# Hybrid transformer step: attention, feed-forward and recurrent layers with adaptive modulation

A Trainium2 kernel in raw Bass, and a series of changes to it. Each change is traced through the code, then its result is given.

The sync engine streams weight tiles into four `raw` slots. The scalar engine writes the high part of each half tile to `w_hi` and raises hi_ready; the vector engine subtracts it from `raw`, writes the remainder to `w_lo` and raises lo_ready; the tensor engine multiplies with both and raises half_used. Sweeps such as att_in, att_out, ff1, ff2 and rec_in share this pipeline, and modulation tiles placed among their weight tiles accumulate in `ps[4]`, get a bias and are reduced through `sel`. Attention runs over four head groups: the tensor engine transposes and scores them, the scalar and vector engines compute the softmax, and the results return through PSUM banks. Every cross-engine order is an explicit semaphore count.

## The inputs

The reference program's inputs, by name, type and shape:

~~~text
x_prompt: float32 [1, 128, 2048]
x_sample: float32 [1, 128, 2048]
c: float32 [1, 2048]
cache_a_k: float32 [1, 1, 128, 8, 128]
cache_a_v: float32 [1, 1, 128, 8, 128]
cache_b_k: float32 [1, 1, 128, 2, 128]
cache_b_v: float32 [1, 1, 128, 2, 128]
state_rg_fwd: float32 [1, 1, 2048]
state_rg_bwd: float32 [1, 1, 2048]
c_ctx: float32 [2048]
w_ada: float32 [2, 2048, 12288]
b_ada: float32 [2, 12288]
g_pre_mix: float32 [2, 2048]
g_post_mix: float32 [2, 2048]
g_pre_ffn: float32 [2, 2048]
g_post_ffn: float32 [2, 2048]
w_att_in: float32 [1, 2048, 4608]
w_att_out: float32 [1, 2048, 2048]
sink_b: float32 [1, 2, 4]
rpb_a: float32 [1, 8, 15, 31]
w_rec_in: float32 [1, 2048, 4096]
conv_w: float32 [1, 4, 2048]
conv_b: float32 [1, 2048]
w_rg_a: float32 [1, 2, 16, 128, 128]
b_rg_a: float32 [1, 2, 2048]
w_rg_x: float32 [1, 2, 16, 128, 128]
b_rg_x: float32 [1, 2, 2048]
rg_lambda: float32 [1, 2, 2048]
w_rec_out: float32 [1, 2048, 2048]
w_ff1: float32 [2, 2048, 8192]
w_ff2: float32 [2, 8192, 2048]
~~~

## The kernel

This version passes the check below. Parts that the changes do not touch are left out, as marked.

~~~python
import concourse.bass as bass
from concourse import mybir
from contextlib import ExitStack
D = 2048
T = 128
NG = 2
P = 128
KC = D // P
FF = 4 * D
HD = 128
NA = 8
NKV = 2
QKV_W = 3 * NA * HD + NA * HD + 2 * NKV * HD
QA0, KA0, VA0, QB0, KB0, VB0 = 0, 1024, 2048, 3072, 4096, 4352
GRID_W = 64
RPB_ROWS, RPB_COLS = 15, 31
EPS = 1e-6
SCALE = float(HD) ** -0.5
BLK = 512
QKV_BLOCKS = QKV_W // BLK
TILE = 4
NRAW = 4
NSPLIT = 4
GELU_C = 0.7978845608028654
# ... lines 25 to 64 left out
def hybrid_step(nc, A, out):
    fp32 = mybir.dt.float32
    fp32r = mybir.dt.float32r
    ALU = mybir.AluOpType
    ACT = mybir.ActivationFunctionType
    AX = mybir.AxisListType.X
    def tiles_of(w):
        return w.rearrange("(t c p) n -> t p c n", c=TILE, p=P)
    W = {
# ... lines 74 to 79 left out
    S = {s.name: s for s in plan(W)}
# ... lines 81 to 84 left out
    with ctx:
        def sb(name, shape, dt=fp32):
            return ctx.enter_context(nc.sbuf_tensor(name, shape, dt))
        def sem(name):
            return ctx.enter_context(nc.semaphore(name))
# ... lines 90 to 95 left out
        R = sb("R", [P, 16384])
# ... lines 97 to 154 left out
        ps = [ctx.enter_context(nc.psum_tensor(f"bank{i}", [P, BLK], fp32)) for i in range(8)]
        raw_landed = [sem(f"raw_landed{i}") for i in range(NRAW)]
        hi_ready = sem("hi_ready")
        lo_ready = sem("lo_ready")
        half_used = sem("half_used")
        ada_used = sem("ada_used")
        g0_done = sem("g0_done")
        chunk_done = sem("chunk_done")
        out_read_act = sem("out_read_act")
        out_read_dve = sem("out_read_dve")
        lo_copied = sem("lo_copied")
        chunk_read = sem("chunk_read")
        hidden_ready = sem("hidden_ready")
        bias_landed = sem("bias_landed")
        gain_landed = sem("gain_landed")
        ada_row = sem("ada_row")
        ada_small = sem("ada_small")
        ada_fin = sem("ada_fin")
        x_landed = sem("x_landed")
        id_landed = sem("id_landed")
        const_landed = sem("const_landed")
        vec_a_landed = sem("vec_a_landed")
        vec_r_landed = sem("vec_r_landed")
        cache_landed = sem("cache_landed")
        rpb_landed = sem("rpb_landed")
        rg_landed = [sem("rg_landed0"), sem("rg_landed1")]
        stored = sem("stored")
        cleared = sem("cleared")
        dve_step = sem("dve_step")
        vec_turned = sem("vec_turned")
        vec_ready = sem("vec_ready")
        cond_tanh = sem("cond_tanh")
        cond_ready = sem("cond_ready")
        lam_abs = sem("lam_abs")
        lam_exp = sem("lam_exp")
        rg_ready = sem("rg_ready")
        x_ready = sem("x_ready")
        ssq_ready = sem("ssq_ready")
        mean_ready = sem("mean_ready")
        rstd_ready = sem("rstd_ready")
        diag_ready = sem("diag_ready")
        turned = sem("turned")
        mod_ready = sem("mod_ready")
        mod_hi = sem("mod_hi")
# ... lines 199 to 226 left out
        gelu_tanh = sem("gelu_tanh")
        gelu_ready = sem("gelu_ready")
        y_ready = sem("y_ready")
        y_hi = sem("y_hi")
        y_split = sem("y_split")
        states_turned = sem("states_turned")
        state_rows_ready = sem("state_rows_ready")
        block = ctx.enter_context(nc.Block())
        def first(it):
            return isinstance(it, int) and it == 0
        RG_GATES_AT, RG_TANHS_AT, RG_DRIVE_AT, RG_SCAN_AT = (0, 2, 3, 5), (2, 3, 5, 7), (3, 4, 6, 7), (0, 1, 3, 5)
        NORM_BANKS = (6, 7, 5)
        PROB_BANKS = ((0, 1, 2), (0, 1, 2), (0, 1, 2), (5, 6, 7))
        NORM_BEFORE = ("att_in_a", "ff1_0", "rec_in_a", "ff1_1")
        NORM_ADA = {0: 8, 1: 20, 2: 28, 3: 44}
        def heads_of(i):
            if i < 2:
                return True, QA0 + i * BLK, KA0 + i * BLK, VA0 + i * BLK, 4 * i, 4
            return False, QB0 + (i - 2) * BLK, KB0 + (i - 2) * HD, VB0 + (i - 2) * HD, NA + i - 2, 1
        def stream(s, it, p):
            return p % NRAW, 16 * (s.pos0 // NRAW + it * (len(s.order) // NRAW) + p // NRAW + 1)
        def released(s, it, p):
            if p >= NRAW:
                at, upto = (s, it), p - NRAW + 1
            elif first(it):
                k = sweeps.index(s)
                if k == 0:
# ... lines 254 to 262 left out
        def iterations(eng, s, body, before):
            body(s, 0, before)
            if s.n == 2:
                body(s, 1, (s, 0))
            elif s.n > 2:
                with eng.Fori(1, s.n) as it:
                    body(s, it, (s, it - 1))
            return s, s.n - 1
        class Steps:
            def __init__(self, eng, sem):
                self.eng, self.sem, self.n, self.ahead = eng, sem, 0, 0
            def __call__(self, ins):
                self.n += 1
                ins.then_inc(self.sem, 1)
                self.eng.wait_ge(self.sem, self.n + self.ahead)
        @block.sync
        def _(sp):
            def tiles(s, it, before):
                m = a = 0
                for p, kind in enumerate(s.order):
# ... lines 283 to 286 left out
                    else:
                        layer, col0 = s.ada_at
                        w, col = W_ada[layer][a], (col0 + it) * BLK
                        a += 1
                    if not isinstance(it, int):
                        col = sp.snap(col)
                    free = released(s, it, p)
                    if free:
                        sp.wait_ge(*free)
                    sp.dma_start(raw[:, p % NRAW, :, :], w[:, :, bass.ds(col, BLK)]).then_inc(raw_landed[p % NRAW], 16)
            sp.dma_start(stage[0:96, 0, :], A["vectors"][0:96, :]).then_inc(vec_a_landed, 16)
            sp.dma_start(ident[:, :], A["ident"]).then_inc(id_landed, 16)
            sp.dma_start(sel[:, :], A["sel"]).then_inc(id_landed, 16)
            for s in sweeps:
                iterations(sp, s, tiles, None)
        @block.gpsimd
        def _(pool):
            def ada_loads(s, it, before):
                b = s.ada0 + it
                layer, col = s.ada_at
                if not isinstance(b, int) or b > 0:
                    pool.wait_ge(ada_row, b)
                src = A["b_ada"][layer:layer + 1, bass.ds((col + it) * BLK, BLK)]
                pool.dma_start(bias_rows[0:NG, :], src.broadcast_to([NG, BLK])).then_inc(bias_landed, 16)
                if s.ada == "gate":
                    name = "g_post_ffn" if col >= 20 else "g_post_mix"
                    pool.wait_ge(ada_fin, b)
                    src = A[name][layer:layer + 1, bass.ds(it * BLK, BLK)]
                    pool.dma_start(gain_rows[:, :], src.broadcast_to([P, BLK])).then_inc(gain_landed, 16)
            def rsqrt(n):
                pool.wait_ge(mean_ready, n)
                nc.gpsimd.tensor_tensor(rstd, mean, half_neg, ALU.pow).then_inc(rstd_ready, 1)
            pool.wait_ge(cleared, 1)
            pool.dma_start(stage[0:112, 1, :], A["vectors"][96:208, :]).then_inc(vec_r_landed, 16)
            pool.dma_start(stage[0:96, 2, :], A["vectors"][208:304, :]).then_inc(vec_r_landed, 16)
            pool.dma_start(x[:, 0, :], A["x_prompt"][0]).then_inc(x_landed, 16)
# ... lines 323 to 326 left out
            pool.dma_start(rope_sin[:, :], A["rope_sin"]).then_inc(const_landed, 16)
            pool.dma_start(sink, A["sink_b"].rearrange("a k g -> a (k g)").broadcast_to([P, 8])).then_inc(const_landed, 16)
            def load_rpb(quad):
                for r in range(2):
                    for rk in range(2):
                        at = 4 * quad * RPB_ROWS * RPB_COLS + (rk - r + 7) * RPB_COLS - 48
                        src = bass.AP(tensor=A["rpb_a"].tensor, offset=at,
                                      ap=[[1, GRID_W], [RPB_ROWS * RPB_COLS, 4], [1, GRID_W]])
                        pool.dma_start(rpb[GRID_W * r:GRID_W * (r + 1), :, GRID_W * rk:GRID_W * (rk + 1)], src)\
                            .then_inc(rpb_landed, 16)
# ... lines 337 to 347 left out
            for a, c0, c1 in (("new_a_k", KA0, VA0), ("new_a_v", VA0, QB0), ("new_b_k", KB0, VB0),
                              ("new_b_v", VB0, QKV_W)):
                pool.dma_start(out[a][0, 0].rearrange("t h d -> t (h d)"), qkv[:, 0, c0:c1]).then_inc(stored, 16)
            pool.wait_ge(bias_used, 1)
            load_rpb(1)
# ... lines 353 to 361 left out
            def rg_loads(s, it, before):
                for j in range(4):
                    if not (first(it) and j < 2):
                        pool.wait_ge(gates_done, 4 * it + j - 1)
                    for k, name in enumerate(("w_rg_a", "w_rg_x")):
                        src = A[name][0, :, bass.ds(4 * it + j, 1), :, :].rearrange("d o k j -> k d (o j)")
                        pool.dma_start(w_rg[:, j % 2, 2 * k:2 * k + 2, :], src).then_inc(rg_landed[j % 2], 16)
                ada_loads(s, it, before)
            pool.wait_ge(xt_ready, 3 * KC // 2)
# ... lines 371 to 386 left out
        def _(pe):
            def ada_tile(s, it, p, a):
# ... lines 389 to 393 left out
                for j in range(TILE):
                    mm = nc.tensor.matmul(ps[4][32 * j:32 * j + 32, :], cond[:, TILE * a + j, :],
                                          raw[:, slot, j, :], start=(a == 0), stop=(a == TILE - 1))
                mm.then_inc(ada_used, 1)
            def ada_end(s, it):
                b = s.ada0 + it
                pe.wait_ge(ada_row, b + 1)
                if not (isinstance(b, int) and b == 0):
                    pe.wait_ge(ada_fin, b)
                if s.name == "rec_in_a" and isinstance(it, int) and it == s.n - 1:
                    pe.wait_ge(gates_read, 4)
                if s.ada == "cols":
                    for m in range(BLK // P):
                        mm = nc.tensor.matmul(ps[5][:, NG * m:NG * m + NG], ada_rows[:, m * P:(m + 1) * P],
                                              sel[:, :], start=True, stop=True)
                else:
                    for g in range(NG):
                        mm = nc.tensor.matmul(ps[5 + g][:, :], sel[:, g:g + 1].broadcast_to([P, P]),
                                              ada_rows[:, :], start=True, stop=True)
                mm.then_inc(ada_small, 1)
            def token_half(s, h, g, hh, begin, end):
                for k in range(2):
# ... lines 416 to 423 left out
            def feature_half(s, h, m, hh, begin, end):
                for k in range(2):
                    c = (2 * hh + k) % KC
                    nc.tensor.matmul(ps[m][:, :], w_hi[:, h, k, m * P:(m + 1) * P], xt[:, c, :],
                                     start=(begin and k == 0), stop=False)
                    mm = nc.tensor.matmul(ps[m][:, 0:NG * T], w_lo[:, h, k, m * P:(m + 1) * P],
                                          xt[:, c, 0:NG * T], start=False, stop=(end and k == 1))
                return mm
            def rg_gates(it, j):
# ... lines 433 to 435 left out
                if not (first(it) and j == 0):
                    pe.wait_ge(gates_read, n)
                if not first(it) and j == 0:
                    pe.wait_ge(ada_fin, S["rec_in_b"].ada0)
                for k in range(4):
                    at = (k % 2) * NG * T
                    mm = nc.tensor.matmul(ps[6 + k // 2][:, at:at + NG * T], w_rg[:, j % 2, k, :],
                                          xc[:, bass.ds(n, 1), :, :].rearrange("p o g t -> p (o g) t"), start=True, stop=True)
                mm.then_inc(gates_done, 1)
            def body(s, it, before):
                lanes = NG if s.mode == "token" else BLK // P
                m = a = 0
                for p, kind in enumerate(s.order):
                    if kind == "A":
                        ada_tile(s, it, p, a)
                        a += 1
                        if s.mode is None and a == 1 and before and before[0].ada:
                            ada_end(*before)
                        continue
                    b, t = divmod(m, s.tiles)
                    blk = it * s.blocks + b
                    for q in range(2):
                        hh = 2 * t + q
                        h = 2 * m + q
                        n = s.half0 + it * s.halves + h
                        if first(it) and s.name == "att_out_a" and hh == 2:
                            att_values(3)
                        if first(it) and b == 0 and s.name in NORM_BEFORE and hh + 3 < KC // 2:
                            turn_normed(NORM_BEFORE.index(s.name), hh + 3, hh + 4)
                        if first(it) and b == 0 and s.xt_ready is not None:
                            s_, base, per = s.xt_ready
                            pe.wait_ge(s_, base + hh // per + 1)
                        if s.out == "gr" and hh in RG_GATES_AT:
                            rg_gates(it, RG_GATES_AT.index(hh))
                        pe.wait_ge(lo_ready, n + 1)
                        if t == s.tiles - 1:
                            continue
                        for lane in range(lanes):
                            if hh == 0:
                                bank_free(s, blk, lane)
                            if s.mode == "token":
                                mm = token_half(s, h % NSPLIT, lane, hh, hh == 0, False)
                            else:
                                mm = feature_half(s, h % NSPLIT, lane, hh, hh == 0, False)
                        mm.then_inc(half_used, 1)
                    if t == s.tiles - 1:
                        for lane in range(lanes):
                            for q in range(2):
                                hh, h = 2 * t + q, 2 * m + q
                                if s.mode == "token":
                                    mm = token_half(s, h % NSPLIT, lane, hh, False, q == 1)
                                else:
                                    mm = feature_half(s, h % NSPLIT, lane, hh, False, q == 1)
                                if lane == lanes - 1:
                                    mm.then_inc(half_used, 1)
                                elif q == 1:
                                    mm.then_inc(g0_done if s.mode == "token" else chunk_done, 1)
                    m += 1
                    if m == (3 if s.out == "gr" else 2) and before and before[0].ada and before[0].skew:
# ... lines 495 to 512 left out
            def turn_normed(n, j0, j1):
                pe.wait_ge(diag_ready, n + 1)
                for j in range(j0, j1):
                    if j == 2:
                        pe.wait_ge(ada_fin, NORM_ADA[n])
                    if j >= 3:
                        pe.wait_ge(mod_ready, n * KC // 2 + j - 2)
                    for c in range(2):
                        for g in range(NG):
                            at = (c * NG + g) * T
                            mm = nc.tensor.matmul(ps[NORM_BANKS[j % 3]][:, at:at + T], x[:, g, (2 * j + c) * P:(2 * j + c + 1) * P],
                                                  diag[:, g, :], start=True, stop=True)
                    mm.then_inc(turned, 1)
            def att_turn(i):
                near, q0, k0, _, h0, nk = heads_of(i)
                if i == 0:
                    pe.wait_ge(out_read_act, NG * QKV_BLOCKS)
                    pe.wait_ge(cache_landed, 16 * 4)
                    pe.wait_ge(const_landed, 16 * 5)
                if i >= 2:
                    pe.wait_ge(heads_ready, i - 1)
                    pe.wait_ge(roped, 3)
                if i in (1, 2):
                    pe.wait_ge(bias_used, i)
                for g in range(NG):
                    for j in range(4):
                        nc.tensor.transpose(ps[g][:, j * T:(j + 1) * T], qkv[:, g, q0 + j * HD:q0 + (j + 1) * HD], ident[:, :])
                for j in range(nk):
                    for g in range(NG):
                        o = ps[2 + g][:, j * T:(j + 1) * T]
                        nc.tensor.transpose(o, qkv[:, g, k0 + j * HD:k0 + (j + 1) * HD], ident[:, :])
                    mm = nc.tensor.transpose(ps[4][:, j * T:(j + 1) * T], ctx_k[:, h0 + j, :], ident[:, :])
                mm.then_inc(qk_turned, 1)
            def att_scores(i):
                near = heads_of(i)[0]
                pe.wait_ge(qk_copied_act, i + 1)
                pe.wait_ge(qk_copied_dve, i + 1)
                for j in range(4):
                    kj = j if near else 0
                    for bank, g, keys in ((5, 0, k_t[:, 0, kj, :]), (6, 1, k_t[:, 1, kj, :]), (7, 1, ck_t[:, kj, :])):
                        mm = nc.tensor.matmul(ps[bank][:, j * T:(j + 1) * T], q_t[:, g, j, :], keys, start=True, stop=True)
                if near:
                    pe.wait_ge(rpb_landed, 16 * 4 * (i + 1))
                    mm = nc.tensor.matmul(ps[4][:, :], flip[:, :], rpb[:, :, :], start=True, stop=True)
                mm.then_inc(scores_done, 1)
            def att_values(i):
                _, q0, _, v0, h0, nk = heads_of(i)
                own_p, own_s, context = (ps[b] for b in PROB_BANKS[i])
                pe.wait_ge(probs_ready, i + 1)
                for j in range(4):
                    nc.tensor.transpose(own_p[:, j * T:(j + 1) * T], prob_p[:, j, :], ident[:, :])
                    nc.tensor.transpose(own_s[:, j * T:(j + 1) * T], prob_s[:, j, 0:T], ident[:, :])
                    mm = nc.tensor.transpose(context[:, j * T:(j + 1) * T], prob_s[:, j, T:2 * T], ident[:, :])
                mm.then_inc(probs_turned, 1)
                pe.wait_ge(probs_copied_act, i + 1)
                pe.wait_ge(probs_copied_dve, i + 1)
                for j in range(nk):
                    n = 4 * T // nk
                    cols = slice(j * n, (j + 1) * n)
                    keys = slice(q0 + j * n, q0 + (j + 1) * n)
                    vj = slice(v0 + j * HD, v0 + (j + 1) * HD)
                    nc.tensor.matmul(ps[3][:, cols], qkv[:, 0, vj], qkv[:, 0, keys], start=True, stop=True)
                    nc.tensor.matmul(ps[2][:, cols], qkv[:, 1, vj], qkv[:, 1, keys], start=True, stop=False)
                    mm = nc.tensor.matmul(ps[2][:, cols], ctx_v[:, h0 + j, :],
                                          pc_t[:, j * (4 // nk):(j + 1) * (4 // nk), :], start=False, stop=True)
                mm.then_inc(pv_done, 1)
            for s in sweeps:
                s.xt_ready = None
            S["att_in_a"].xt_ready = (xt_ready, 0, 1)
            S["att_out_a"].xt_ready = (heads_ready, 0, 2)
            S["ff1_0"].xt_ready = (xt_ready, KC // 2, 1)
            S["rec_in_a"].xt_ready = (xt_ready, 2 * KC // 2, 1)
# ... lines 585 to 587 left out
            pe.wait_ge(id_landed, 32)
            nc.tensor.transpose(ps[5][:, 0:96], stage[0:96, 0, :], ident[0:96, 0:96]).then_inc(vec_turned, 1)
            pe.wait_ge(vec_r_landed, 32)
            nc.tensor.transpose(ps[6][:, 0:112], stage[0:112, 1, :], ident[0:112, 0:112])
            nc.tensor.transpose(ps[6][:, 112:208], stage[0:96, 2, :], ident[0:96, 0:96]).then_inc(vec_turned, 1)
            pe.wait_ge(vec_ready, 2)
            pe.wait_ge(cond_ready, 1)
            last = iterations(pe, S["ada0"], body, None)
            ada_end(*last)
            turn_normed(0, 0, 3)
            last = iterations(pe, S["att_in_a"], body, None)
            last = iterations(pe, S["att_in_b"], body, last)
            ada_end(*last)
            att_turn(0)
            att_scores(0)
            for i in range(3):
                att_turn(i + 1)
                att_scores(i + 1)
                att_values(i)
            last = iterations(pe, S["att_out_a"], body, None)
            last = iterations(pe, S["att_out_b"], body, last)
            turn_normed(1, 0, 3)
            last = iterations(pe, S["ff1_0"], body, None)
            last = iterations(pe, S["ff2_0"], body, last)
            turn_normed(2, 0, 3)
            last = iterations(pe, S["rec_in_a"], body, None)
            last = iterations(pe, S["rec_in_b"], body, last)
            ada_end(*last)
            last = iterations(pe, S["rec_out"], body, None)
            pe.wait_ge(scanned, KC)
            nc.tensor.matmul(ps[6][0:2 * KC, 0:P], states, ident[:, :], start=True, stop=True).then_inc(states_turned, 1)
            ada_end(*last)
            pe.wait_ge(state_rows_ready, 1)
# ... lines 621 to 624 left out
        def _(act):
            def split(s, it, h):
# ... lines 627 to 640 left out
                nc.scalar.activation(w_hi[:, h % NSPLIT, :, :], raw[:, slot, 2 * q:2 * q + 2, :], ACT.Copy)\
                    .then_inc(hi_ready, 1)
            def split_early(name, h0, h1):
                for h in range(h0, h1):
                    split(S[name], 0, h)
            def out_ready(s, blk, g):
                if g == 0:
                    act.wait_ge(g0_done, s.token0 + blk + 1)
                else:
                    act.wait_ge(half_used, s.half0 + (blk + 1) * 2 * s.tiles)
# ... lines 651 to 687 left out
            def rg_roots(it):
                act.wait_ge(gates_read, 4 * it + 4)
                flat = root.rearrange("p c d n -> p (c d n)")
                nc.scalar.activation(flat, flat, ACT.Sqrt).then_inc(roots_ready, 1)
            def gelu_squares(blk):
                act.wait_ge(chunk_read, 4 * (S["rec_in_b"].feature0 + blk) + 4)
                if first(blk):
                    act.wait_ge(conv_ready, KC)
                else:
                    act.wait_ge(y_ready, blk)
                nc.scalar.activation(gel, gr[:, bass.ds(4 * blk, 4), :], ACT.Square,
                                     scale=(0.044715 * GELU_C) ** 0.5).then_inc(gelu_square, 1)
            def gelu_tanhs(blk):
                act.wait_ge(gelu_arg, blk + 1)
                nc.scalar.activation(gel, gel, ACT.Tanh).then_inc(gelu_tanh, 1)
# ... lines 703 to 724 left out
            def flush(last):
                s, it = last
                blk = it * s.blocks + s.blocks - 1
                if s.mode == "token":
                    for g in range(NG):
                        token_out(s, blk, g)
                else:
                    for m in range(4):
                        feature_out(s, blk, m)
# ... lines 734 to 742 left out
            def norm(n, ahead, h0):
                for j in range(KC // 2):
                    if j >= h0:
                        split_early(ahead, j, j + 1)
                    act.wait_ge(mod_ready, n * KC // 2 + j + 1)
                    nc.scalar.activation(xt[:, 2 * j:2 * j + 2, 0:NG * T],
                                         h_mod[:, j % 2].rearrange("p c g t -> p c (g t)"), ACT.Copy).then_inc(mod_hi, 1)
            def att_copy_qk(i):
                n = heads_of(i)[5] * T
                act.wait_ge(qk_turned, i + 1)
                nc.scalar.activation(q_t[:, 0].rearrange("p h t -> p (h t)"), ps[0][:, :], ACT.Copy)
                nc.scalar.activation(k_t[:, 0].rearrange("p h t -> p (h t)")[:, 0:n], ps[2][:, 0:n], ACT.Copy)\
                    .then_inc(qk_copied_act, 1)
            def att_scale(i):
                act.wait_ge(scores_done, i + 1)
                nc.scalar.activation(prob_s[:, :, T:2 * T], ps[7][:, :].rearrange("p (h t) -> p h t", h=4), ACT.Copy, scale=SCALE)
                if i >= 2:
                    nc.scalar.activation(prob_s[:, :, 0:T], ps[6][:, :].rearrange("p (h t) -> p h t", h=4), ACT.Copy, scale=SCALE)
                nc.scalar.activation(prob_p.rearrange("p h t -> p (h t)"), ps[5][:, :], ACT.Copy, scale=SCALE).then_inc(scores_scaled, 1)
            def att_exp(i):
                act.wait_ge(max_ready, i + 1)
                if i >= 2:
                    nc.scalar.activation(sink_e, sink_e, ACT.Exp)
                for g, pr in ((0, prob_p), (1, prob_s)):
                    for j in range(4):
                        e = nc.scalar.activation(pr[:, j, :], pr[:, j, :], ACT.Exp, bias=mx[:, g, j:j + 1],
                                                 accum_out=den[:, g, j:j + 1])
                e.then_inc(exp_done, 1)
            def att_copy_probs(i):
                q0 = heads_of(i)[1]
                act.wait_ge(probs_turned, i + 1)
                nc.scalar.activation(qkv[:, 0, q0:q0 + BLK], ps[PROB_BANKS[i][0]][:, :], ACT.Copy).then_inc(probs_copied_act, 1)
            def att_heads(i):
                act.wait_ge(pv_done, i + 1)
                for g in range(NG):
                    e = nc.scalar.activation(xt[:, 4 * i:4 * i + 4, g * T:(g + 1) * T],
                                             ps[3 - g][:, :].rearrange("p (h t) -> p h t", h=4), ACT.Copy)
                e.then_inc(heads_hi, 1)
            steps = Steps(act, act_step)
            hidden0 = {"ff2_0": 0, "ff2_1": 4 * FF // BLK}
            act.wait_ge(vec_ready, 1)
            nc.scalar.activation(silu_t[:, 0, :], vec_a[:, 0:2 * KC], ACT.Tanh, scale=0.5).then_inc(cond_tanh, 1)
            act.wait_ge(lam_abs, 1)
            nc.scalar.activation(lam_t[:, 1, :], lam_t[:, 0, :], ACT.Exp, scale=-1.0).then_inc(lam_exp, 1)
            squares_of_x(0)
            split_early("att_in_a", 0, 1)
            norm(0, "att_in_a", 1)
            last = iterations(act, S["att_in_a"], body, None)
            last = iterations(act, S["att_in_b"], body, last)
            split_early("att_out_a", 0, 2)
            flush(last)
            att_copy_qk(0)
            split_early("att_out_a", 2, 4)
            att_scale(0)
            att_exp(0)
            att_copy_qk(1)
            for i in range(4):
                att_copy_probs(i)
                if i < 3:
                    att_scale(i + 1)
                att_heads(i)
                if i < 3:
                    att_exp(i + 1)
                if i < 2:
                    att_copy_qk(i + 2)
            last = iterations(act, S["att_out_a"], body, None)
            last = iterations(act, S["att_out_b"], body, last)
            split_early("ff1_0", 0, 2)
            flush(last)
            split_early("ff1_0", 2, 4)
            squares_of_x(1)
            norm(1, "ff1_0", 4)
            last = iterations(act, S["ff1_0"], body, None)
            last = iterations(act, S["ff2_0"], body, last)
            split_early("rec_in_a", 0, 2)
            flush(last)
            split_early("rec_in_a", 2, 4)
# ... lines 820 to 845 left out
        def _(dve):
            steps = Steps(dve, dve_step)
            V = nc.vector
            def split(s, it, h):
# ... lines 850 to 857 left out
                V.tensor_tensor(w_lo[:, h % NSPLIT, :, :], raw[:, slot, 2 * q:2 * q + 2, :],
                                w_hi[:, h % NSPLIT, :, :].bitcast(fp32), ALU.subtract).then_inc(lo_ready, 1)
            def split_early(name, h0, h1):
                for h in range(h0, h1):
                    split(S[name], 0, h)
            def token_out(s, blk, g):
                if s.out == "op":
                    dve.wait_ge(out_read_act, NG * (s.token0 + blk) + g + 1)
                    dst = gate[:, g, bass.ds((s.col0 + blk) * BLK, BLK)]
                    V.tensor_tensor(dst, ps[g][:, :], dst, ALU.mult).then_inc(out_read_dve, 1)
# ... lines 868 to 878 left out
            def ada_rows_out(s, it):
                b = s.ada0 + it
                dve.wait_ge(ada_used, TILE * (b + 1))
                dve.wait_ge(bias_landed, 16 * (b + 1))
                if not (isinstance(b, int) and b == 0):
                    dve.wait_ge(ada_small, b)
                V.tensor_tensor(ada_rows[:, :], ps[4][:, :], bias_rows[:, :], ALU.add).then_inc(ada_row, 1)
            def ada_store(s, it):
                b = s.ada0 + it
                dve.wait_ge(ada_small, b + 1)
                if s.ada == "cols":
                    base = s.ada_at[1] - (12 if s.ada_at[1] >= 12 else 0)
                    flat = ada_cols[:, :, :, :].rearrange("p a c g -> p (a c g)")
                    V.tensor_copy(flat[:, bass.ds((base + it) * 4 * NG, 4 * NG)], ps[5][:, 0:4 * NG]).then_inc(ada_fin, 1)
                else:
                    dve.wait_ge(gain_landed, 16 * (s.gate0 + it + 1))
                    for g in range(NG):
                        e = V.tensor_tensor(gate[:, g, bass.ds(it * BLK, BLK)], ps[5 + g][:, :], gain_rows[:, :], ALU.mult)
                    e.then_inc(ada_fin, 1)
# ... lines 898 to 937 left out
            def gate_of(s, blk):
                return {"att_out_a": 12, "att_out_b": 12, "ff2_0": S["ff2_0"].ada0 + blk + 1,
                        "rec_out": S["rec_in_a"].ada0 + 4, "ff2_1": S["ff2_1"].ada0 + blk + 1}[s.name]
            def flush(last):
                s, it = last
                blk = it * s.blocks + s.blocks - 1
                if s.mode == "token":
                    if s.out == "op":
                        dve.wait_ge(ada_fin, gate_of(s, blk))
                    for g in range(NG):
                        token_out(s, blk, g)
                else:
                    for m in range(4):
                        feature_out(s, blk, m)
            def mean_of(sums, b):
                steps(V.tensor_reduce(mean, sums, AX, ALU.add))
                V.tensor_scalar(mean, mean, 1.0 / D, EPS, ALU.mult, ALU.add).then_inc(mean_ready, 1)
# ... lines 955 to 965 left out
            def norm_scale(n, ahead, h):
                dve.wait_ge(ssq_ready, 4 * (n + 1))
                mean_of(ssq_x, 2)
                split_early(ahead, h, h + 1)
                dve.wait_ge(rstd_ready, 2 * n + 1)
                for g in range(NG):
                    e = V.tensor_scalar(diag[:, g, :], ident[:, :], rstd[:, g:g + 1], None, ALU.mult)
                e.then_inc(diag_ready, 1)
# ... lines 974 to 978 left out
                def rest(j):
                    dve.wait_ge(mod_hi, n * KC // 2 + j + 1)
                    V.tensor_tensor(xt[:, 2 * j:2 * j + 2, NG * T:2 * NG * T],
                                    h_mod[:, j % 2].rearrange("p c g t -> p c (g t)"),
                                    xt[:, 2 * j:2 * j + 2, 0:NG * T].bitcast(fp32), ALU.subtract).then_inc(xt_ready, 1)
# ... lines 984 to 999 left out
            def rope():
                for n, (c0, c1) in enumerate(((QB0, QB0 + BLK), (QB0 + BLK, KB0), (KB0, VB0))):
                    h = (c1 - c0) // HD
                    qk = qkv[:, 1, c0:c1].rearrange("p (h a f) -> p h a f", h=h, a=2)
                    x1, x2 = qk[:, :, :, 0:32], qk[:, :, :, 32:64]
                    cos = rope_cos[:, :].rearrange("p (a f) -> p a f", a=2).unsqueeze(1).broadcast_to([P, h, 2, 32])
                    sin = rope_sin[:, :].rearrange("p (a f) -> p a f", a=2).unsqueeze(1).broadcast_to([P, h, 2, 32])
                    V.tensor_tensor(rope_a[:, 0:h], x2, sin, ALU.mult)
                    steps(V.tensor_tensor(rope_b[:, 0:h], x1, sin, ALU.mult))
                    V.tensor_tensor(x1, x1, cos, ALU.mult)
                    steps(V.tensor_tensor(x2, x2, cos, ALU.mult))
                    V.tensor_tensor(x1, x1, rope_a[:, 0:h], ALU.subtract)
                    V.tensor_tensor(x2, x2, rope_b[:, 0:h], ALU.add).then_inc(roped, 1)
                    dve.wait_ge(roped, n + 1)
            def att_copy_qk(i):
                n = heads_of(i)[5] * T
                dve.wait_ge(qk_turned, i + 1)
                V.tensor_copy(q_t[:, 1].rearrange("p h t -> p (h t)"), ps[1][:, :])
                V.tensor_copy(k_t[:, 1].rearrange("p h t -> p (h t)")[:, 0:n], ps[3][:, 0:n])
                V.tensor_copy(ck_t.rearrange("p h t -> p (h t)")[:, 0:n], ps[4][:, 0:n]).then_inc(qk_copied_dve, 1)
            def att_max(i):
                near = i < 2
                dve.wait_ge(scores_done, i + 1)
                if near:
                    steps(V.tensor_tensor(rpb[:, :, :], ps[4][:, :].rearrange("p (h t) -> p h t", h=4),
                                          window[:, :].unsqueeze(1).broadcast_to([P, 4, T]), ALU.add))
                    V.scalar_tensor_tensor(out=prob_s[:, :, 0:T], in0=ps[6][:, :].rearrange("p (h t) -> p h t", h=4),
                                           scalar=SCALE, in1=rpb[:, :, :], op0=ALU.mult, op1=ALU.add).then_inc(bias_used, 1)
                    dve.wait_ge(bias_used, i + 1)
                dve.wait_ge(scores_scaled, i + 1)
                V.tensor_reduce(mx[:, 0, :], prob_p, AX, ALU.max)
                steps(V.tensor_reduce(mx[:, 1, :], prob_s, AX, ALU.max))
                if not near:
                    sinks = sink[:, 4 * (i - 2):4 * (i - 1)].unsqueeze(1).broadcast_to([P, NG, 4])
                    steps(V.tensor_tensor(mx, mx, sinks, ALU.max))
                    steps(V.tensor_tensor(sink_e, sinks, mx, ALU.subtract))
                V.tensor_scalar(mx, mx, -1.0, None, ALU.mult).then_inc(max_ready, 1)
            def att_norm(i):
                dve.wait_ge(exp_done, i + 1)
                if i >= 2:
                    steps(V.tensor_tensor(den, den, sink_e, ALU.add))
                steps(V.reciprocal(den, den))
                V.tensor_tensor(prob_p, prob_p, den[:, 0, :].unsqueeze(2).broadcast_to([P, 4, T]), ALU.mult)
                V.tensor_tensor(prob_s, prob_s, den[:, 1, :].unsqueeze(2).broadcast_to([P, 4, 2 * T]), ALU.mult)\
                    .then_inc(probs_ready, 1)
            def att_copy_probs(i):
                q0 = heads_of(i)[1]
                dve.wait_ge(probs_turned, i + 1)
                V.tensor_copy(qkv[:, 1, q0:q0 + BLK], ps[PROB_BANKS[i][1]][:, :])
                V.tensor_copy(pc_t.rearrange("p h t -> p (h t)"), ps[PROB_BANKS[i][2]][:, :]).then_inc(probs_copied_dve, 1)
            def att_heads(i):
                dve.wait_ge(heads_hi, i + 1)
                for g in range(NG):
                    e = V.tensor_tensor(xt[:, 4 * i:4 * i + 4, (NG + g) * T:(NG + g + 1) * T],
                                        ps[3 - g][:, :].rearrange("p (h t) -> p h t", h=4),
                                        xt[:, 4 * i:4 * i + 4, g * T:(g + 1) * T].bitcast(fp32), ALU.subtract)
                e.then_inc(heads_ready, 1)
            def decay_rates():
                lam = vec_r[:, LAM:LAM + 2 * KC]
                L = [lam_t[:, a, :] for a in range(6)]
                V.tensor_scalar(vec_r[:, B_A:B_A + 4 * KC], vec_r[:, B_A:B_A + 4 * KC], 0.5, None, ALU.mult)
                V.scalar_tensor_tensor(out=L[0], in0=lam, scalar=-1.0, in1=lam, op0=ALU.mult, op1=ALU.max)\
# ... lines 1062 to 1077 left out
                def param(base, m):
                    return vec_r[:, bass.ds(base + 4 * blk + m, 1)]
                def wait_taps(k):
                    dve.wait_ge(conv_step, 3 * blk + k)
# ... lines 1082 to 1125 left out
            def gelu_arguments(blk):
                dve.wait_ge(gelu_square, blk + 1)
                V.scalar_tensor_tensor(out=gel, in0=gel, scalar=GELU_C, in1=gr[:, bass.ds(4 * blk, 4), :],
                                       op0=ALU.add, op1=ALU.mult).then_inc(gelu_arg, 1)
# ... lines 1130 to 1151 left out
            V.tensor_copy(vec_r[:, :], ps[6][:, 0:208]).then_inc(vec_ready, 1)
            dve.wait_ge(vec_ready, 2)
            decay_rates()
            last = iterations(dve, S["ada0"], body, None)
            norm_scale(0, "att_in_a", 0)
            ada_store(*last)
            norm(0, 2 * KC, "att_in_a", 1)
            last = iterations(dve, S["att_in_a"], body, None)
            last = iterations(dve, S["att_in_b"], body, last)
            split_early("att_out_a", 0, 2)
            flush(last)
            ada_rows_out(*last)
            ada_store(*last)
            att_copy_qk(0)
            rope()
            att_max(0)
            att_copy_qk(1)
            split_early("att_out_a", 2, 3)
            att_norm(0)
            for i in range(4):
                att_copy_probs(i)
                if i < 3:
                    att_max(i + 1)
                att_heads(i)
                if i < 2:
                    att_copy_qk(i + 2)
                if i == 2:
                    split_early("att_out_a", 3, 4)
                if i < 3:
                    att_norm(i + 1)
            last = iterations(dve, S["att_out_a"], body, None)
            last = iterations(dve, S["att_out_b"], body, last)
            split_early("ff1_0", 0, 2)
            flush(last)
            residual(1, "ff1_0")
            norm_scale(1, "ff1_0", 3)
            norm(1, 4 * KC, "ff1_0", 4)
            last = iterations(dve, S["ff1_0"], body, None)
            last = iterations(dve, S["ff2_0"], body, last)
            split_early("rec_in_a", 0, 2)
            flush(last)
            residual(2, "rec_in_a")
# ... lines 1194 to 1196 left out
            last = iterations(dve, S["rec_in_b"], body, last)
            split_early("rec_out", 0, 2)
            flush(last)
            ada_rows_out(*last)
            split_early("rec_out", 2, 4)
            gelu_arguments(3)
            ada_store(*last)
# ... lines 1204 to 1228 left out
_OUTS = [("y_prompt", (1, T, D)), ("y_sample", (1, T, D)),
# ... lines 1230 to 1232 left out
_WHOLE = ["x_prompt", "x_sample", "cache_a_k", "cache_a_v", "cache_b_k", "cache_b_v", "w_ada", "b_ada",
# ... lines 1234 to 1251 left out
def kernel(**inputs):
# ... lines 1253 to 1263 left out
    for name, a in host.items():
        arrays[f"in_{name}"] = a
        A[name] = nc.dram_tensor(f"in_{name}", a.shape, mybir.dt.from_np(a.dtype), kind="ExternalInput").ap()
    for name, shape in _OUTS:
        out[name] = nc.dram_tensor(f"out_{name}", shape, mybir.dt.float32, kind="ExternalOutput").ap()
# ... lines 1269 to 1272 left out
~~~

## The check

Each version is built for the chip and then run in the instruction-level simulator with its race detector on. The run must end, and the outputs must be finite and agree with the reference within bounds. A version can fail by a data race (a PSUM bank conflict among them), a semaphore race, a deadlock, NaN or inf, wrong values, a read of memory that it has not written, or a refusal by the build. The simulator fills memory that was never written with NaN and refuses most reads of bytes that still belong to an earlier tile.

## Change 1, to the kernel above

~~~diff
--- before.py
+++ after.py
@@ -1161,7 +1161,9 @@
             split_early("att_out_a", 0, 2)
             flush(last)
             ada_rows_out(*last)
+            split_early("att_out_a", 2, 3)
             ada_store(*last)
+            split_early("att_out_a", 3, 4)
             att_copy_qk(0)
             rope()
             att_max(0)
~~~

The change adds two split_early calls on the vector engine, for halves 2 and 3 of att_out_a, around ada_store, and leaves the later calls in place. Two things are to be checked: whether lo_ready rises exactly once for each half that the tensor engine consumes, and whether hi_ready for halves 2 and 3 can be reached without waiting on later vector work.

Each vector split ends in `.then_inc(lo_ready, 1)` on the instruction that reads `raw`. Counted from the start of att_out_a, halves 0 and 1 bring lo_ready to 2, and the two new calls bring 3 and 4. The calls after `att_copy_qk(1)` and under `if i == 2:` split halves 2 and 3 again and bring 5 and 6. The lines of `released` that name its count are left out, but these reads raise no other count, so a release that counts them takes 4 to mean that the slot of halves 2 and 3 may be refilled. The second pass over half 3 stands behind `att_heads(2)`, and no count holds the sync engine's load for it: the load overwrites `raw` under that read. The surplus also lets `pe.wait_ge(lo_ready, n + 1)` pass early from half 4 on, but that lies behind att_values(3), whose probs_ready comes after the second pass.

The scalar engine splits halves 2 and 3 after `att_copy_qk(0)`, which needs qk_turned 1. `att_turn(0)` stands behind `ada_end(*last)`, which needs ada_row from `ada_rows_out(*last)`, ahead of both new calls. hi_ready therefore needs no later vector work.

Verdict: it fails with a data race.

Result: the version failed with a data race.

~~~text
RaceCondition: Single-core race (core 0)
WRITE(raw) without proper synchronization with prior op READ(raw) which is DVE instruction #261, but this WRITE is only synchronized with DVE instructions through #253. The current op is SDMA packets on HWDGE queue of SP (qSPDynamicHW) engines 0,1,2,3,4,5,6,7,8,9,10,11,12,13,14,15 (#113 on engine 0).
Prior Instruction I-10895 : DVE TensorTensor wait:S[hi_ready]>=76 out=[dt.float32r@w_lo_set+3072:[[4096, 128], [1, 1024]]] in=[dt.float32@raw_set+5120:[[8192, 128], [1, 1024]], dt.float32@w_hi_set+3072:[[4096, 128], [1, 1024]]] op=AluOpType.subtract  update:S[lo_ready]++1
[cut]
~~~

## Change 2, to the kernel above

~~~diff
--- before.py
+++ after.py
@@ -600,9 +600,10 @@
             ada_end(*last)
             att_turn(0)
             att_scores(0)
-            for i in range(3):
-                att_turn(i + 1)
-                att_scores(i + 1)
+            for i in range(4):
+                if i < 3:
+                    att_turn(i + 1)
+                    att_scores(i + 1)
                 att_values(i)
             last = iterations(pe, S["att_out_a"], body, None)
             last = iterations(pe, S["att_out_b"], body, last)
~~~

The change extends the tensor engine's attention loop to a fourth pass that calls att_values(3), while the call in att_out_a stays. Two things are to be checked: whether ps[2] and ps[3] are left unwritten while att_heads(3) reads them, and whether probs_turned and pv_done rise once for each index that their waiters count.

In the fourth pass att_values(3) writes `ps[3]` and `ps[2]` and raises pv_done to 4. The scalar engine's `att_heads(3)` reads both as `ps[3 - g]` and raises heads_hi to 4; only then does the vector engine's `att_heads(3)` read them. The tensor engine meanwhile enters att_out_a. At hh 0 and 1 it waits for heads_ready 1, from `base + hh // per + 1` with per 2, and at hh 2 it calls att_values(3) before that wait. The call needs probs_ready, probs_copied_act and probs_copied_dve at 4. All three stand there already, and the vector engine raises its two before it reads bank 3. The matmul into `ps[3]` is therefore ordered behind nothing that ends this read. The Trainium skill's PSUM page makes two engines on one bank and quadrant at the same time a hardware collision.

probs_turned and pv_done now rise five times, while their waiters count `i + 1` up to 4. The first call satisfies these; the fifth increments have no waiter, and no second copy answers to hold the repeated call back.

Verdict: it fails with a data race.

Result: the version failed with a data race.

~~~text
PsumBankConflict: PSUM bank conflict (core 0): PE WRITE(bank3) and the earlier DVE READ(bank3) both use PSUM bank 3, partitions 0-31, and nothing orders them: the earlier instruction is DVE instruction #266 and engine PE is only synchronized with DVE instructions through #265. Two engines may not access one 2048-byte PSUM bank within the same 32-partition quadrant at the same time, reads included and whether or not their bytes overlap (here partitions 0-127 on DVE and 0-127 on PE): the bank is one single-ported RAM per partition and the hardware does not arbitrate. On trn2 the NEFF runs to completion and NRT reports TRAINIUM_NC_ERROR_TYPE_PSUM_COLLISION (NRT_EXEC_COMPLETED_WITH_ERR, code 1004), a colliding read can return corrupted data and a colliding Activation or DVE write is mostly dropped; measured for every pairing of a PE write, an Activation read or write and a DVE read or write in one block, clean across quadrants and across banks. Order the two with a semaphore wait, or put them on different banks. (neuron-cc's scheduler fences such pairs, in a pass concourse does not run; Tile serializes the accesses to each PSUM bank.)
[cut]
~~~

## Change 3, to the kernel above

~~~diff
--- before.py
+++ after.py
@@ -458,8 +458,6 @@
                         hh = 2 * t + q
                         h = 2 * m + q
                         n = s.half0 + it * s.halves + h
-                        if first(it) and s.name == "att_out_a" and hh == 2:
-                            att_values(3)
                         if first(it) and b == 0 and s.name in NORM_BEFORE and hh + 3 < KC // 2:
                             turn_normed(NORM_BEFORE.index(s.name), hh + 3, hh + 4)
                         if first(it) and b == 0 and s.xt_ready is not None:
@@ -600,9 +598,10 @@
             ada_end(*last)
             att_turn(0)
             att_scores(0)
-            for i in range(3):
-                att_turn(i + 1)
-                att_scores(i + 1)
+            for i in range(4):
+                if i < 3:
+                    att_turn(i + 1)
+                    att_scores(i + 1)
                 att_values(i)
             last = iterations(pe, S["att_out_a"], body, None)
             last = iterations(pe, S["att_out_b"], body, last)
@@ -791,8 +790,8 @@
             last = iterations(act, S["att_in_b"], body, last)
             split_early("att_out_a", 0, 2)
             flush(last)
+            split_early("att_out_a", 2, 4)
             att_copy_qk(0)
-            split_early("att_out_a", 2, 4)
             att_scale(0)
             att_exp(0)
             att_copy_qk(1)
~~~

The change moves att_values(3) from att_out_a into the attention loop and puts the scalar engine's split of att_out_a halves 2 and 3 before att_copy_qk(0). Two things are to be checked: whether the half_used and raw_landed counts that this split needs are reachable before att_copy_qk(0), and whether banks 5 to 7 are free when att_values(3) writes them.

Halves 2 and 3 use `w_hi` slots 2 and 3, last read by att_in_b. The tensor engine raises half_used for every half of att_in_b inside `body`, ahead of `ada_end(*last)` and `att_turn(0)`. `att_copy_qk(0)` raises only qk_copied_act, which only `att_scores` awaits. Neither `att_turn` nor `att_scores` reads `raw`, so no slot is freed by them. In the kernel above this split already stands before `att_scale(0)`, with the tensor engine not yet in att_out_a, so its raw_landed counts need nothing from that sweep. Both counts are reachable one step earlier.

Banks 5 to 7 last receive `att_scores(3)`. The scalar engine's `att_scale(3)` reads all three and raises scores_scaled to 4; `att_max(3)` waits for that and raises max_ready, `att_exp(3)` raises exp_done, and `att_norm(3)` raises probs_ready to 4. att_values(3) waits for that 4 before its transposes. In `att_max` the vector engine reads bank 6 only for i < 2. `att_norm(3)` also follows the vector engine's `att_heads(2)`, which waits for heads_hi 3, so banks 2 and 3 are read out too.

Verdict: it passes the check.

Result: the version passed the check.
